# A change to a kernel

A Trainium2 kernel in raw Bass for eight cores. Each change is traced through the code before it is run; then its result is given, and at the end why.

## The inputs

From the reference program:

~~~python
D_MODEL = 1024
BATCH = 16
SEQ = 2048
DEPTH = 2
DEC_BATCH = 8
DEC_SEQ = 16
PAST_LEN = 2048
CHUNK = 64
Q_BLOCK = 128
A_HEADS = 4
A_HALF_DIM = 64
A_QK_DIM = 2 * A_HALF_DIM
A_V_DIM = 2 * A_HALF_DIM
A_WIDTH = A_HEADS * A_V_DIM
LAMBDA_INIT_0 = 0.2
N_BUCKETS = 32
MAX_DISTANCE = 128
B_GROUPS = 4
B_GROUP_DIM = 128
B_WIDTH = B_GROUPS * B_GROUP_DIM
B_CHUNK = 128
L0_SIZES = [A_HEADS * A_QK_DIM, A_HEADS * A_QK_DIM, A_WIDTH, A_WIDTH, B_WIDTH, B_WIDTH, B_WIDTH]
L0_SPLITS = [int(s) for s in np.cumsum(L0_SIZES)[:-1]]
L0_IN = int(sum(L0_SIZES))
C_WIDTH = D_MODEL
CONV_WIDTH = 31
L1_IN = 3 * C_WIDTH
RMS_EPS = 1e-6
LN_EPS = 1e-5
def setup_inputs(seed: int = 0) -> dict:
    key = jax.random.key(seed)
    ks = jax.random.split(key, 26)
    def nrm(k, shape, s):
        return jax.random.normal(k, shape, jnp.float32) * s
    return {
        "x_prompt": nrm(ks[0], (BATCH, SEQ, D_MODEL), 1.0),
        "x_sample": nrm(ks[1], (DEC_BATCH, DEC_SEQ, D_MODEL), 1.0),
        "cache_k0": nrm(ks[2], (DEC_BATCH, PAST_LEN, A_HEADS, A_QK_DIM), 1.0),
        "cache_v0": nrm(ks[3], (DEC_BATCH, PAST_LEN, A_HEADS, A_V_DIM), 1.0),
        "state_conv1": nrm(ks[4], (DEC_BATCH, CONV_WIDTH - 1, C_WIDTH), 0.5),
        "rel_bias": nrm(ks[5], (N_BUCKETS, A_HEADS), 0.5),
        "norm_g0": 1.0 + nrm(ks[6], (D_MODEL,), 0.02),
        "w_in0": nrm(ks[7], (D_MODEL, L0_IN), D_MODEL ** -0.5),
        "lambda_q1": nrm(ks[8], (A_HALF_DIM,), 0.1),
        "lambda_k1": nrm(ks[9], (A_HALF_DIM,), 0.1),
        "lambda_q2": nrm(ks[10], (A_HALF_DIM,), 0.1),
        "lambda_k2": nrm(ks[11], (A_HALF_DIM,), 0.1),
        "subln_g0": 1.0 + nrm(ks[12], (A_V_DIM,), 0.02),
        "gv_ln_g0": 1.0 + nrm(ks[13], (B_GROUPS, B_GROUP_DIM), 0.02),
        "gv_ln_b0": nrm(ks[14], (B_GROUPS, B_GROUP_DIM), 0.02),
        "w_s0": nrm(ks[15], (B_GROUPS, B_CHUNK, B_CHUNK), B_CHUNK ** -0.5),
        "b_s0": 1.0 + nrm(ks[16], (B_GROUPS, B_CHUNK), 0.1),
        "w_out0": nrm(ks[17], (A_WIDTH + B_WIDTH, D_MODEL), (A_WIDTH + B_WIDTH) ** -0.5),
        "norm_g1": 1.0 + nrm(ks[18], (D_MODEL,), 0.02),
        "w_in1": nrm(ks[19], (D_MODEL, L1_IN), D_MODEL ** -0.5),
        "w_dw1": nrm(ks[20], (CONV_WIDTH, C_WIDTH), CONV_WIDTH ** -0.5),
        "b_dw1": nrm(ks[21], (C_WIDTH,), 0.02),
        "conv_ln_g1": 1.0 + nrm(ks[22], (C_WIDTH,), 0.02),
        "conv_ln_b1": nrm(ks[23], (C_WIDTH,), 0.02),
        "w_out1": nrm(ks[24], (C_WIDTH, D_MODEL), C_WIDTH ** -0.5),
        "final_g": 1.0 + nrm(ks[25], (D_MODEL,), 0.02),
    }
~~~

## The kernel

This version passes the check below. Parts that the changes do not touch are left out, as marked.

~~~python
import math
from contextlib import ExitStack
import numpy as np
import concourse.bass as bass
import concourse.mybir as mybir
from concourse.bass_utils import run_bass_kernel_spmd
F32 = mybir.dt.float32
BF16 = mybir.dt.bfloat16
AF = mybir.ActivationFunctionType
ALU = mybir.AluOpType
AX = mybir.AxisListType
NCORES = 8
D = 1024
SEQ = 2048
NTILE = SEQ // 128
NT = 33
SAMPLE = 4
NSAMPLE = 16
NEG = -80000.0
GC = 0.7978845608028654
P_BANKS = ("pA", "pB")
S_BANKS = ("pS0", "pS1", "pM")
NPT = 5
PITCH = SEQ + 32
class Seen:
    def __init__(self, engine):
        self.engine = engine
        self.value = {}
    def wait_ge(self, sem, value):
        if value > self.value.get(id(sem), 0):
            self.value[id(sem)] = value
            self.engine.wait_ge(sem, value)
def prompt_tile(n):
    return n if n < SAMPLE else n - 1
def seq_of(n):
    return prompt_tile(n) // NTILE
def rows_of(n):
    t = prompt_tile(n) % NTILE
    return slice(t * 128, (t + 1) * 128)
def blocks_of(n):
    return 17 if n == SAMPLE else prompt_tile(n) % NTILE + 1
def width_of(n):
    return NSAMPLE if n == SAMPLE else 128
def key_slot(n, j):
    if n == SAMPLE or seq_of(n) == 0:
        return j
    return 16 if j == 0 else j - 1
def position(t):
    return t if t < SAMPLE else t + 1
def make_groups():
    groups, t = [[SAMPLE, position(0)]], 1
    for size in (4, 4, 4, 3, 4, 4, 4, 4):
        groups.append([position(k) for k in range(t, t + size)])
        t += size
    return groups
GROUPS = make_groups()
NG = len(GROUPS)
ENDS = [0, 4, NG - 1]
def tiles_of(g):
    return GROUPS[g]
def offset_of(g, i):
    return sum(width_of(n) for n in GROUPS[g][:i])
def tokens_of(g):
    return offset_of(g, len(GROUPS[g]))
def number_of(g, i):
    return sum(len(x) for x in GROUPS[:g]) + i
def segments(g):
    if g == 0:
        return [(2, 0, 0, NSAMPLE), (0, 0, NSAMPLE, 128)]
    t = prompt_tile(GROUPS[g][0])
    return [(t // NTILE, t % NTILE * 128, 0, tokens_of(g))]
def segments_upto(s):
    return sum(len(segments(k // 8)) for k in range(s % 3, s + 1, 3))
def ends_sequence(g):
    return g in ENDS
def kept_rows(g):
    return NSAMPLE if g == 0 else 30
def work_order():
    out = [("X", n, 0) for n in range(3)]
    out.extend([("A0", 0, 0), ("SETB", 0, 0), ("A0c", 0, 0), ("A0b", 0, 0), ("A0", 1, 0), ("A0c", 1, 0), ("A0b", 1, 0)])
    out.extend((k, n, 0) for k in ("K", "V", "Q") for n in range(2))
    out.extend((k, 0, 0) for k in ("G2", "SETN", "G2b", "G1", "SETW", "G2c", "SETC", "G0", "G1b", "G2d", "G3", "ZV"))
    out.append(("QK", 0, (0, 0)))
    for n in range(NT):
# ... lines 85 to 128 left out
        if n == NT - 1:
            beside = [("PREP", 0, 0), ("N1L", 0, 0), ("N1L", 0, 1), ("POST", n - 1, 3), ("FIN", n - 1, 0), ("FINb", n - 1, 0)]
            beside.extend([("CW", 0, 0), ("N1", 0, 0), ("N1L", 1, 0), ("N1", 0, 1), ("N1L", 1, 1), ("OT", n - 1, 0), ("G4", n, 0), ("G4b", n, 0)])
            beside.extend([("NB", 0, 0), ("W1B", 0, 0), ("CW", 0, 1), ("N1", 1, 0), ("N1L", 1, 2), ("NB", 0, 1), ("O", n - 1, 0), ("CW", 0, 2), ("N1", 1, 1)])
            beside.extend([("N1L", 1, 3), ("NB", 1, 0), ("O", n - 1, 1), ("CW", 0, 3), ("N1", 1, 2), ("NB", 1, 1), ("CW", 0, 4), ("N1", 1, 3), ("NB", 1, 2)])
            beside.extend([("CW", 0, 5), ("CW", 0, 6), ("CW", 0, 7), ("NB", 1, 3)])
        slots = spread(beside, n)
        nq = len(chunks(n))
        for h in range(4):
            for q in range(nq):
                out.extend(slots[h * nq + q])
                if h > 0 and q == min(1, nq - 1):
                    out.append(("POST", n, h - 1))
                if q + 1 < nq:
                    out.append(("QK", n, (h, q + 1)))
                elif h < 3:
                    out.append(("QK", n, (h + 1, 0)))
                elif n + 1 < NT:
                    out.append(("QK", n + 1, (0, 0)))
            out.append(("PV", n, h))
    last = NT - 1
    out.extend([("POST", last, 3), ("FIN", last, 0)])
    closing = {0: [("ONES", 0, 0)], 1: [("FINb", last, 0)], 3: [("OT", last, 0)], 4: [("O", last, 0), ("O", last, 1), ("WO1", 0, 0)], 6: [("PASS2", 0, 0), ("WO1", 1, 0)], 8: [("WO1", 2, 0)], 9: [("WO1", 3, 0)]}
    late = {
        4: [("P2A", 0), ("P2A", 1), ("P2C", 0)],
        5: [("P2A", 2), ("P2C", 1), ("P2B", 0), ("P2A", 3), ("P2C", 2), ("P2B", 1)],
        6: [("P2A", 4), ("P2C", 3), ("P2B", 2), ("P2A", 5), ("P2C", 4), ("P2B", 3)],
        7: [("P2A", 6), ("P2C", 5), ("P2B", 4), ("P2A", 7), ("P2C", 6), ("P2B", 5), ("XT", 0)],
        8: [("P2C", 7), ("P2B", 6), ("P2B", 7), ("XT", 1), ("TL", (0, 0)), ("TL", (0, 1)), ("XT", 2)],
        9: [("TL", (1, 0)), ("TL", (1, 1)), ("XT", 3), ("TL", (2, 0))],
        10: [("TL", (2, 1)), ("TL", (3, 0)), ("TL", (3, 1))],
    }
    steps = [(g, c) for g in range(NG) for c in range(8)]
    for s in range(len(steps) + 18):
        g, c = s // 8, s % 8
        norms, tails = [], []
        for gg, key in ((g - 1, c), (g - 2, c + 8)):
            if 0 <= gg < NG:
                for kind, x in late.get(key, []):
                    i = x[0] if kind == "TL" else x
                    if kind in ("XT", "TL") and i >= len(tiles_of(gg)):
                        continue
                    if kind == "XT":
                        out.append((kind, gg, x))
                    elif kind == "TL":
                        tails.append((kind, gg, x))
                    else:
                        norms.append((kind, gg, x))
        def tail():
            if tails:
                out.append(tails.pop(0))
                _, gg, (i, j) = out[-1]
                if j == 1:
                    out.append(("TF", gg, i))
        half = len(norms) if c == 0 else (len(norms) + 1) // 2
        if s < len(steps):
            out.extend([("PB", g, c), ("PA", g, c)])
        out.extend(closing.get(s, []))
        out.extend(norms[:half])
        if c != 7:
            tail()
        if s < len(steps):
            out.append(("PG", g, c))
            if 0 < g < NG - 1:
                if 4 <= c < 4 + len(tiles_of(g + 1)):
                    out.append(("NB", g + 1, c - 4))
                if 2 <= c < 2 + len(tiles_of(g + 1)):
                    out.append(("N1", g + 1, c - 2))
                if c < len(tiles_of(g + 1)):
                    out.append(("N1L", g + 1, c))
        out.extend(norms[half:])
        tail()
        if 3 <= s < len(steps) + 3:
            out.append(("CV", *steps[s - 3]))
        if 4 <= s < len(steps) + 4:
            out.append(("ST", *steps[s - 4]))
            if steps[s - 4][1] == 7:
                out.append(("P2S", steps[s - 4][0], 0))
        while tails:
            tail()
        if c == 7 and s < len(steps) and ends_sequence(g):
            out.extend([("TRU", g, 0), ("TRU", g, 1)])
    return out
def spread(beside, n):
    cost = dict.fromkeys(("K", "V", "Q", "G0", "G1", "G2", "G3", "O"), 28)
    cost.update({"A0b": 8, "OT": 8, "NB": 8, "G4": 4})
    total = sum(cost.get(p[0], 0) for p in beside)
    nq = len(chunks(n))
    pv = 2 * blocks_of(n)
    first = max(0, (total / 4 + pv) / nq - pv)
    share = [first if q == 0 else (total / 4 - first) / (nq - 1) for q in range(nq)] if nq > 1 else [total / 4]
    slots, room, used = [], 0, 0
    rest = list(beside)
    for k in range(4 * nq):
        room += share[k % nq]
        mine = []
        while rest and (k == 4 * nq - 1 or used + cost.get(rest[0][0], 0) / 2 <= room):
            used += cost.get(rest[0][0], 0)
            mine.append(rest.pop(0))
        slots.append(mine)
    return slots
def score_pieces():
    return [(n, h, q) for n in range(NT) for h in range(4) for q in range(len(chunks(n)))]
def count_uses(order):
    used = dict.fromkeys(("pA", "pB", "pS0", "pS1", "pM", "pO0", "pO1", "pT"), 0)
    table = {}
    turn = {"P": 0, "S": 0, "T": 0}
    def use(key, bank):
        table[key] = (bank, used[bank])
        used[bank] += 1
    for piece in order:
        kind, n, x = piece
        if kind in ("A0b", "OT", "NB", "G4"):
            use(piece, "pT")
        elif kind in ("K", "V", "Q", "G0", "G1", "G2", "G3", "O"):
# ... lines 244 to 275 left out
def halves(n, q):
    j0, j1 = chunks(n)[q]
    cut = max(j0, j1 - 256 // width_of(n))
    return [(cut, j1)] + ([(j0, cut)] if cut > j0 else [])
def chunks(n):
    nb = blocks_of(n)
    step = 512 // width_of(n)
    return [(max(0, j - step), j) for j in range(nb, 0, -step)]
def build_program():
    nc = bass.Bass("TRN2", target_bir_lowering=False)
    st = ExitStack()
    def din(name, shape, dt=F32):
        return nc.dram_tensor(name, shape, dt, kind="ExternalInput")
    def dout(name, shape):
        return nc.dram_tensor(name, shape, F32, kind="ExternalOutput")
# ... lines 291 to 329 left out
    gd_d = nc.dram_tensor("gd_scr", [4, 384], F32)
    x1_d = nc.dram_tensor("x1_scr", [33, 128, D], F32)
    u_d = nc.dram_tensor("u_scr", [3, D, PITCH], BF16)
    def sem(name):
        return st.enter_context(nc.semaphore(name))
    def ps(name, shape, dt):
        return st.enter_context(nc.psum_tensor(name, shape, dt))
    def sb(name, shape, dt):
        return st.enter_context(nc.sbuf_tensor(name, shape, dt))
    cache = ExitStack()
    KS = cache.enter_context(nc.sbuf_tensor("KS", [128, 4, 17 * 128], BF16))
    VS = cache.enter_context(nc.sbuf_tensor("VS", [128, 17, 4, 130], BF16))
    cache.close()
    setup = ExitStack()
    def sbs(name, shape):
        return setup.enter_context(nc.sbuf_tensor(name, shape, F32))
# ... lines 346 to 351 left out
    flipb = setup.enter_context(nc.sbuf_tensor("flipb", [128, 128], BF16))
    nearb = setup.enter_context(nc.sbuf_tensor("nearb", [128, 2, 4, 128], BF16))
    scb = setup.enter_context(nc.sbuf_tensor("scb", [128, 8, 31], BF16))
    zero = setup.enter_context(nc.sbuf_tensor("zero", [128, 8, 32], BF16))
# ... lines 356 to 358 left out
    cols = sb("cols", [128, 5, 8], F32)
    nhalf = sb("nhalf", [128, 8], F32)
    stt = sb("stt", [128, 64], F32)
    layer0 = ExitStack()
    def sb0(name, shape, dt):
        return layer0.enter_context(nc.sbuf_tensor(name, shape, dt))
# ... lines 365 to 367 left out
    KT = sb0("KT", [128, 4, 17 * 128], BF16)
    VA = sb0("VA", [128, 17, 4, 130], BF16)
    PT = sb0("PT", [128, NPT, 2, 512], BF16)
    BT = sb0("BT", [128, 4, 2, 128], BF16)
    BTS = sb0("BTS", [128, 4, 2, NSAMPLE], BF16)
# ... lines 373 to 375 left out
    ZU = sb0("ZU", [128, 512], BF16)
    ZVB = sb0("ZVB", [128, 512], BF16)
    SGB = sb0("SGB", [128, 512], BF16)
    SGA = sb0("SGA", [128, 2, 512], BF16)
# ... lines 380 to 383 left out
    T = sb0("T", [128, 7, 512], F32)
# ... lines 385 to 389 left out
    def sb1(name, shape, dt):
        return layer1.enter_context(nc.sbuf_tensor(name, shape, dt))
    cw = sb1("cw", [128, 8, 4, 8, 32], BF16)
    w1b = sb1("w1b", [128, 3, 8, 256], BF16)
    XN = sb1("XN", [128, 2, 8, 512], BF16)
# ... lines 395 to 406 left out
    SG = sb1("SG", [128, 2, 8, 512], BF16)
    yb = sb1("yb", [128, 2, 8, 512], BF16)
    ysq = sb1("ysq", [128, 2, 512], BF16)
    mr = sb1("mr", [128, 3, 512], F32)
    t1 = sb1("t1", [128, 3, 512], F32)
# ... lines 412 to 417 left out
    pT_ = transposes.enter_context(nc.psum_tensor("pT_", [128, 1024], BF16))
# ... lines 419 to 422 left out
    NLAM = stt[:, 5:6]
# ... lines 424 to 465 left out
    mean2, std, inv_std, centered, normed, silu, c_ready = (sem(n) for n in ("mean2", "std", "inv_std", "centered", "normed", "silu", "c_ready"))
# ... lines 467 to 469 left out
    def complete(*key):
        b, k = uses[key]
        return full[b], k + 1
    def copied(*key):
        b, k = uses[key]
        return out[b], k + 1
    def free(*key):
        b, k = uses[key]
        return out[b], k
    def x_loads(n):
        return 16 * (n // 4 + 1)
    def projections_done(at):
        at.wait_ge(*complete("G3", NT - 1, 0))
    def attention_done(at):
        projections_done(at)
        at.wait_ge(pv_done, 8 * NT)
    def layer0_done(at):
        attention_done(at)
        for slot in range(4):
            at.wait_ge(x1_kept[slot], 16 * len(range(slot, NT, 4)))
        at.wait_ge(k_kept, 16 * NT)
        at.wait_ge(v_kept, 16 * NT)
        at.wait_ge(gv_kept, 16)
    tile_at = [(g, i) for g in range(NG) for i in range(len(tiles_of(g)))]
    def step_of(g, c):
        return 8 * g + c
    def piece_before(kind, g, c, back):
        s = step_of(g, c) - back
        return (kind, s // 8, s % 8) if s >= 0 else None
    def kv_slot(kind, n):
        return (0 if kind == "K" else 1) + (5 if n == 1 else 0)
    def runs(ap):
        return ap.rearrange("p dt e -> p (dt e)").rearrange("p (a e) -> p a e", e=1024)
    def bcast_rows(t, n):
        return bass.AP(t, 0, [[0, 128], [1, n]])
    def tensor_program(pe):
        at = Seen(pe)
        def input_of(n):
            return oT if n == 1 else xnT
        def project(piece, j):
            b = uses[piece][0]
            at.wait_ge(w0_in[j], 16)
            at.wait_ge(*copied("A0b", piece[1], 0))
            at.wait_ge(*free(*piece))
            for dt in range(8):
                mm = pe.matmul(bank[b][:, :], input_of(piece[1])[:, dt, :], w0[:, j, dt, :], start=dt == 0, stop=dt == 7)
            mm.then_inc(full[b], 1)
        def transpose8(piece, source):
            at.wait_ge(*free(*piece))
            for a in range(8):
                tr = pe.transpose(pT_[:, a * 128 : (a + 1) * 128], source[:, a * 128 : (a + 1) * 128], idb[:, :])
            tr.then_inc(full["pT"], 1)
        def project_transposed(piece, j):
            b = uses[piece][0]
            at.wait_ge(w0_in[j], 16)
            at.wait_ge(*copied("A0b", piece[1], 0))
            at.wait_ge(*free(*piece))
            for h in range(4):
                for dt in range(8):
                    mm = pe.matmul(bank[b][:, h * 128 : (h + 1) * 128], w0[:, j, dt, h * 128 : (h + 1) * 128], input_of(piece[1])[:, dt, :], start=dt == 0, stop=dt == 7)
            mm.then_inc(full[b], 1)
        columns = {"V": 2, "G0": 3, "G1": 4, "G2": 5, "G3": 6}
        for piece in order:
# ... lines 533 to 624 left out
            elif kind in ("PB", "PA", "PG"):
# ... lines 626 to 628 left out
                at.wait_ge(*((w1a_in[s], 32) if x < 6 else (w1b_in[s], 16)))
                at.wait_ge(*copied("NB", n, len(tiles_of(n)) - 1))
                at.wait_ge(*free(*piece))
                for dt in range(8):
# ... lines 633 to 635 left out
            elif kind == "CV":
# ... lines 637 to 647 left out
                mm.then_inc(full[b], 1)
            elif kind == "ST":
                Tn = tokens_of(n)
                at.wait_ge(ones_ready, 1)
                at.wait_ge(*copied("CV", n, x))
                at.wait_ge(*free("ST", n, "m"))
                mm = pe.matmul(bank["pO0"][:, 0:Tn], onesb[:, :], yb[:, n % 2, x, 0:Tn], start=x == 0, stop=x == 7)
                if x == 7:
                    mm.then_inc(full["pO0"], 1)
                at.wait_ge(*free("ST", n, "s"))
                mm = pe.matmul(bank["pO1"][:, 0:Tn], onesb[:, :], ysq[:, x % 2, 0:Tn], start=x == 0, stop=x == 7)
                if x == 7:
                    mm.then_inc(full["pO1"], 1)
            elif kind == "TRU":
                n_o = kept_rows(n)
                at.wait_ge(uo_ready, 8 * (ENDS.index(n) + 1))
                at.wait_ge(idf1_in, 16)
                at.wait_ge(*free(*piece))
                for cc in range(4):
                    tr = pe.transpose(bank["pM"][0:n_o, cc * 128 : (cc + 1) * 128], uo[:, x * 4 + cc, 0:n_o], idf1[:, :])
                tr.then_inc(full["pM"], 1)
            elif kind == "TL":
                i, j = x
                w = width_of(tiles_of(n)[i])
                at.wait_ge(c_ready, 8 * n + 8)
                at.wait_ge(wo1_in[j], 32)
                at.wait_ge(*free(*piece))
                b = uses[piece][0]
                for ct in range(8):
                    mm = pe.matmul(bank[b][0:w, :], yb[:, n % 2, ct, offset_of(n, i) : offset_of(n, i) + w], wo1[:, j, ct, :], start=ct == 0, stop=ct == 7)
                mm.then_inc(full[b], 1)
    def scalar_program(act):
        at = Seen(act)
        for piece in order:
            kind, n, x = piece
            if kind == "A0":
                at.wait_ge(x_in[n % 4], x_loads(n))
# ... lines 685 to 687 left out
                at.wait_ge(o_sq, 4 * (n - 2) if n > 2 else 0)
                act.activation(out=xs[:, :], in_=xg[:, n % 4, :], func=AF.Square, accum_out=stt[:, 8 + 2 * (n % 2) : 9 + 2 * (n % 2)]).then_inc(sumsq, 1)
            elif kind in ("K", "V"):
                b = uses[piece][0]
                at.wait_ge(*complete(*piece))
                if n > 1:
                    at.wait_ge(zu_ready, n)
                act.activation(out=T[:, kv_slot(kind, n), :], in_=bank[b][:, :], func=AF.Copy).then_inc(out[b], 1)
            elif kind == "Q":
                b = uses[piece][0]
# ... lines 698 to 704 left out
            elif kind == "SETC":
                at.wait_ge(lam_prod, 4)
                act.activation(out=stt[:, 2:4], in_=stt[:, 0:2], func=AF.Exp).then_inc(lam_exp, 1)
            elif kind in ("G0", "G3"):
                b = uses[piece][0]
# ... lines 710 to 713 left out
                elif n > 0:
                    at.wait_ge(*copied("G3", n - 1, 0))
                act.activation(out=T[:, 4, :], in_=bank[b][:, :], func=AF.Tanh, scale=0.5).then_inc(gate_tanh, 1)
            elif kind in ("G1", "G2"):
                b = uses[piece][0]
# ... lines 719 to 728 left out
                act.activation(out=T[:, ta, :], in_=bank[b][:, :], func=AF.Copy)
                act.activation(out=T[:, tb_, :], in_=bank[b][:, :], func=AF.Square).then_inc(out[b], 1)
            elif kind == "G1b":
                at.wait_ge(zu_poly, n + 1)
                act.activation(out=T[:, 1, :], in_=T[:, 1, :], func=AF.Tanh, scale=GC).then_inc(zu_tanh, 1)
            elif kind == "G2b":
                at.wait_ge(gv_poly, n + 1)
                act.activation(out=T[:, 3, :], in_=T[:, 3, :], func=AF.Tanh, scale=GC).then_inc(gv_tanh, 1)
            elif kind == "QK":
                h, q = x
# ... lines 739 to 743 left out
                for k, (j0, j1) in enumerate(halves(n, q)):
                    b = uses[(*piece, k)][0]
                    e = (j1 - j0) * 2 * w
                    at.wait_ge(*complete(*piece, k))
                    act.activation(out=PT[:, p % NPT, k, 0:e], in_=bank[b][:, 0:e], func=AF.Exp, scale=0.125).then_inc(out[b], 1)
            elif kind == "FIN":
                w = width_of(n)
                at.wait_ge(o_ms, n)
                at.wait_ge(*complete("A0b", min(n + 2, NT - 1), 0))
                for h in range(4):
                    at.wait_ge(*copied("PV", n, h))
                    r = slice(h * 128, (h + 1) * 128)
                    act.activation(out=xs[0:w, r], in_=T[0:w, 5 + n % 2, r], func=AF.Square, accum_out=stt[0:w, 36 + h : 37 + h]).then_inc(o_sq, 1)
            elif kind == "N1":
                k = number_of(n, x)
                projections_done(at)
                at.wait_ge(x1_in[k % 2], 16 * (k // 2 + 1))
                if k >= 2:
                    at.wait_ge(*complete("NB", *tile_at[k - 2]))
                at.wait_ge(x1_rstd, k - 1 if k > 1 else 0)
                act.activation(out=xs1[:, k % 2, :], in_=x1n[:, k % 2, :], func=AF.Square, accum_out=stt[:, 44 + 2 * (k % 2) : 45 + 2 * (k % 2)]).then_inc(x1_sumsq, 1)
            elif kind == "PASS2":
                layer0_done(at)
            elif kind == "PB":
                Tn = tokens_of(n)
                attention_done(at)
                at.wait_ge(*complete(*piece))
                if piece_before("PA", n, x, 2):
                    at.wait_ge(*copied(*piece_before("PA", n, x, 2)))
                act.activation(out=tb[:, x % 2, 0:Tn], in_=bank["pA"][:, 0:Tn], func=AF.Tanh, scale=0.5).then_inc(out["pA"], 1)
            elif kind == "PG":
                Tn = tokens_of(n)
                at.wait_ge(*complete(*piece))
                if n >= 2:
                    at.wait_ge(c_ready, 8 * (n - 2) + x + 1)
                act.activation(out=SG[:, n % 2, x, 0:Tn], in_=bank["pS0"][:, 0:Tn], func=AF.Silu).then_inc(out["pS0"], 1)
            elif kind == "CV":
                Tn = tokens_of(n)
                at.wait_ge(*complete(*piece))
                if n >= 2:
                    at.wait_ge(*complete("TL", n - 2, (len(tiles_of(n - 2)) - 1, 1)))
                at.wait_ge(o_sq, 4 * NT)
                act.activation(out=yb[:, n % 2, x, 0:Tn], in_=bank["pS1"][:, 0:Tn], func=AF.Identity, bias=cols[:, 2, x : x + 1])
                act.activation(out=ysq[:, x % 2, 0:Tn], in_=bank["pS1"][:, 0:Tn], func=AF.Square, bias=cols[:, 2, x : x + 1]).then_inc(out["pS1"], 1)
            elif kind == "P2S":
                Tn = tokens_of(n)
                at.wait_ge(full["pO0"], n + 2)
                at.wait_ge(eps_ready, 1)
                at.wait_ge(normed, 8 * n)
                act.activation(out=mr[:, 0, 0:Tn], in_=bank["pO0"][:, 0:Tn], func=AF.Copy, scale=1.0 / 1024)
                act.activation(out=mr[:, 2, 0:Tn], in_=bank["pO0"][:, 0:Tn], func=AF.Square, scale=1.0 / 1024).then_inc(out["pO0"], 1)
                at.wait_ge(*copied("ST", n, "s"))
                act.activation(out=mr[:, 1, 0:Tn], in_=mr[:, 1, 0:Tn], func=AF.Sqrt, bias=stt[:, 56:57]).then_inc(std, 1)
            elif kind == "P2C":
                Tn = tokens_of(n)
                k = step_of(n, x)
                a = t1[:, k % 3, 0:Tn]
                at.wait_ge(normed, k + 1)
                act.activation(out=a, in_=a, func=AF.Silu, scale=cols[:, 3, x : x + 1], bias=cols[:, 4, x : x + 1]).then_inc(silu, 1)
            elif kind == "TF":
                k = number_of(n, x)
                w = width_of(tiles_of(n)[x])
                at.wait_ge(*copied("TL", n, (x, 1)))
                at.wait_ge(fin_sumsq, k)
                at.wait_ge(fin_rstd, k - 1 if k > 1 else 0)
                act.activation(out=junk1[0:w, :], in_=xt[0:w, k % 4, :], func=AF.Square, accum_out=stt[0:w, 48 + 2 * (k % 2) : 49 + 2 * (k % 2)]).then_inc(fin_sumsq, 1)
    def vector_program(dve):
        at = Seen(dve)
        at.wait_ge(idf_in, 16)
        dve.tensor_copy(idb[:, :], idf[:, :]).then_inc(idb_ready, 1)
        for piece in order:
# ... lines 815 to 818 left out
            elif kind == "A0b":
                at.wait_ge(cols_in, 16)
                at.wait_ge(*complete(*piece))
                if n > 1:
                    at.wait_ge(*complete("G3", n - 1, 0))
                dve.tensor_tensor((oT if n == 1 else xnT)[:, :, :], pT_[:, :].rearrange("p (a b) -> p a b", a=8), cols[:, 0, :].unsqueeze(2).to_broadcast([128, 8, 128]), ALU.mult).then_inc(out["pT"], 1)
            elif kind == "K":
                at.wait_ge(*copied(*piece))
# ... lines 827 to 837 left out
            elif kind == "SETB":
                at.wait_ge(rb_in, 48)
                dve.tensor_tensor(rb8[:, :], rbt[:, :], rb15[:, :], ALU.subtract).then_inc(bias_prep, 1)
                at.wait_ge(bias_prep, 1)
                dve.tensor_scalar(rb8[:, :], rb8[:, :], 8.0, None, ALU.mult).then_inc(bias_prep, 1)
# ... lines 843 to 860 left out
            elif kind == "SETC":
# ... lines 862 to 871 left out
                at.wait_ge(lam_exp, 1)
                dve.tensor_tensor(stt[:, 4:5], stt[:, 3:4], stt[:, 2:3], ALU.subtract).then_inc(lam_ready, 1)
                at.wait_ge(lam_ready, 1)
                dve.tensor_scalar(NLAM, stt[:, 4:5], -0.2, None, ALU.add).then_inc(lam_ready, 1)
# ... lines 876 to 894 left out
            elif kind == "G2c":
# ... lines 896 to 901 left out
                at.wait_ge(gv_mean2, n + 1)
                dve.scalar_tensor_tensor(stt[:, 20:24], stt[:, 20:24], 1.0 / 128, stt[:, 24:28], ALU.mult, ALU.subtract).then_inc(gv_var, 1)
            elif kind == "G2d":
                at.wait_ge(gv_rstd, n + 1)
# ... lines 906 to 920 left out
            elif kind == "POST":
# ... lines 922 to 926 left out
                if n > 0:
                    at.wait_ge(*copied("PV", n - 1, x))
                dve.reciprocal(stt[0:w, r0 : r0 + 2], bank[b][0:w, 128:259:130]).then_inc(o_recip, 1)
                at.wait_ge(o_recip, 4 * n + x + 1)
                dve.tensor_tensor(stt[0:w, r0 + 1 : r0 + 2], stt[0:w, r0 + 1 : r0 + 2], stt[0:w, 5:6], ALU.mult).then_inc(o_lam, 1)
# ... lines 932 to 958 left out
            elif kind == "N1":
                k = number_of(n, x)
                at.wait_ge(x1_rstd, k + 1)
                dve.tensor_scalar(xs1[:, k % 2, :], x1n[:, k % 2, :], stt[:, 45 + 2 * (k % 2) : 46 + 2 * (k % 2)], None, ALU.mult).then_inc(x1_scaled, 1)
            elif kind == "NB":
                w = width_of(tiles_of(n)[x])
                at.wait_ge(*complete(*piece))
                if n >= 2:
                    at.wait_ge(*complete("PG", n - 2, 7))
                dve.tensor_tensor(XN[:, n % 2, :, offset_of(n, x) : offset_of(n, x) + w], pT_[:, :].rearrange("p (a b) -> p a b", a=8)[:, :, 0:w], cols[:, 1, :].unsqueeze(2).to_broadcast([128, 8, w]), ALU.mult).then_inc(out["pT"], 1)
            elif kind == "PASS2":
                layer0_done(at)
            elif kind == "PA":
                Tn = tokens_of(n)
                s = step_of(n, x)
                at.wait_ge(*complete(*piece))
                at.wait_ge(*copied("PB", n, x))
                if ends_sequence(n):
                    n_o = kept_rows(n)
                    e = NSAMPLE if n == 0 else Tn
                    if n > 0:
                        at.wait_ge(*complete("TRU", ENDS[ENDS.index(n) - 1], 1))
                    dve.scalar_tensor_tensor(uo[:, x, 0:n_o], tb[:, x % 2, e - n_o : e], 1.0, bank["pB"][:, e - n_o : e], ALU.add, ALU.mult).then_inc(uo_ready, 1)
                if s >= 3:
                    at.wait_ge(u_kept[s % 3], 16 * segments_upto(s - 3))
                dve.scalar_tensor_tensor(u[:, s % 3, 0:Tn], tb[:, x % 2, 0:Tn], 1.0, bank["pB"][:, 0:Tn], ALU.add, ALU.mult).then_inc(out["pB"], 1)
            elif kind == "P2S":
                Tn = tokens_of(n)
                at.wait_ge(full["pO1"], n + 2)
                at.wait_ge(*copied("ST", n, "m"))
                R_ = mr[:, 1, 0:Tn]
                dve.scalar_tensor_tensor(R_, bank["pO1"][:, 0:Tn], 1.0 / 1024, mr[:, 2, 0:Tn], ALU.mult, ALU.subtract).then_inc(out["pO1"], 1)
                at.wait_ge(std, n + 1)
                dve.reciprocal(R_, R_).then_inc(inv_std, 1)
            elif kind == "P2A":
                Tn = tokens_of(n)
                k = step_of(n, x)
                a = t1[:, k % 3, 0:Tn]
                at.wait_ge(c_ready, k - 2 if k > 2 else 0)
                at.wait_ge(*copied("ST", n, "m"))
                dve.tensor_tensor(a, yb[:, n % 2, x, 0:Tn], mr[:, 0, 0:Tn], ALU.subtract).then_inc(centered, 1)
                at.wait_ge(inv_std, n + 1)
                at.wait_ge(centered, k + 1)
                dve.tensor_tensor(a, a, mr[:, 1, 0:Tn], ALU.mult).then_inc(normed, 1)
            elif kind == "P2B":
                Tn = tokens_of(n)
                k = step_of(n, x)
                at.wait_ge(silu, k + 1)
                at.wait_ge(*copied("PG", n, x))
                dve.tensor_tensor(yb[:, n % 2, x, 0:Tn], t1[:, k % 3, 0:Tn], SG[:, n % 2, x, 0:Tn], ALU.mult).then_inc(c_ready, 1)
            elif kind == "TRU":
                n_o = kept_rows(n)
                at.wait_ge(*complete(*piece))
                at.wait_ge(c1_kept, 16 * ENDS.index(n))
                dve.tensor_scalar(cst[0:n_o, x * 512 : (x + 1) * 512], bank["pM"][0:n_o, :], 0.5, None, ALU.mult).then_inc(out["pM"], 1)
            elif kind == "TL":
                i, j = x
                k = number_of(n, i)
                w = width_of(tiles_of(n)[i])
                xv = xt[0:w, k % 4, j * 512 : (j + 1) * 512]
                at.wait_ge(xt_in[k % 4], 16 * (k // 4 + 1))
                at.wait_ge(*complete(*piece))
                b = uses[piece][0]
                dve.tensor_tensor(xv, xv, bank[b][0:w, :], ALU.add).then_inc(out[b], 1)
            elif kind == "TF":
                k = number_of(n, x)
                w = width_of(tiles_of(n)[x])
                at.wait_ge(fin_rstd, k + 1)
                at.wait_ge(fgb_in, 16)
                at.wait_ge(*copied("TL", n, (x, 1)))
                c = 49 + 2 * (k % 2)
                dve.scalar_tensor_tensor(xt[0:w, k % 4, :], xt[0:w, k % 4, :], stt[0:w, c : c + 1], fgb[0:w, :], ALU.mult, ALU.mult).then_inc(y_ready, 1)
            elif kind == "ZV":
                at.wait_ge(gv_ln, n + 1)
                if n > 0:
                    at.wait_ge(*complete("G4", n - 1, 0))
                dve.tensor_copy(ZVB[:, :], T[:, 3, :]).then_inc(zv_ready, 1)
    def gpsimd_program(pool):
        at = Seen(pool)
# ... lines 1038 to 1049 left out
        for piece in order:
# ... lines 1051 to 1124 left out
            elif kind == "W1":
                at.wait_ge(pv_done, 8 * (SAMPLE + 1))
                at.wait_ge(halo_kept, 48)
                s, part = (1, 0, 2)[n // 2], slice(3 * (n % 2), 3 * (n % 2) + 3)
                pool.dma_start(out=runs(w1a[:, s, :, :])[:, part, :], in_=w1av[s, :, part, :]).then_inc(w1a_in[s], 16)
            elif kind == "PREP":
                projections_done(at)
# ... lines 1132 to 1136 left out
            elif kind == "CW":
# ... lines 1138 to 1141 left out
                op.then_inc(cw_ready, 1)
            elif kind == "N1":
                k = number_of(n, x)
                c = 44 + 2 * (k % 2)
                ss, rs = stt[:, c : c + 1], stt[:, c + 1 : c + 2]
                at.wait_ge(x1_sumsq, k + 1)
                at.wait_ge(x1_scaled, k - 1 if k > 1 else 0)
                pool.tensor_scalar(rs, ss, 1.0 / 1024, 1e-6, ALU.mult, ALU.add).then_inc(x1_ms, 1)
                at.wait_ge(x1_ms, k + 1)
                pool.tensor_tensor(rs, rs, nhalf[:, 0:1], ALU.pow).then_inc(x1_rstd, 1)
            elif kind == "WO1":
                projections_done(at)
                at.wait_ge(*complete("O", NT - 1, 1))
                j, part = n // 2, slice(2 * (n % 2), 2 * (n % 2) + 2)
                pool.dma_start(out=runs(wo1[:, j, :, :])[:, part, :], in_=wout1_d.ap()[j].rearrange("a p e -> p a e")[:, part, :]).then_inc(wo1_in[j], 16)
            elif kind == "ONES":
                attention_done(at)
                pool.memset(onesb[:, :], 1.0).then_inc(ones_ready, 1)
            elif kind == "XT":
                k = number_of(n, x)
                tile = tiles_of(n)[x]
                w = width_of(tile)
                if k >= 4:
                    at.wait_ge(y_kept[k % 4], 16 * (k // 4))
                pool.dma_start(out=xt[0:w, k % 4, :], in_=x1_d.ap()[tile, 0:w, :]).then_inc(xt_in[k % 4], 16)
            elif kind == "TF":
                k = number_of(n, x)
                w = width_of(tiles_of(n)[x])
                c = 48 + 2 * (k % 2)
                ss, rs = stt[0:w, c : c + 1], stt[0:w, c + 1 : c + 2]
# ... lines 1172 to 1176 left out
    def sync_program(sp):
        at = Seen(sp)
# ... lines 1179 to 1181 left out
        sp.dma_start(out=idf[:, :], in_=cid_d.ap()).then_inc(idf_in, 16)
        sp.dma_start(out=cols[:, :, :], in_=cols_d.ap()).then_inc(cols_in, 16)
        for n in range(2):
            sp.dma_start(out=xg[:, n, :], in_=x_d.ap()[0, rows_of(n), :]).then_inc(x_in[n], 16)
# ... lines 1186 to 1196 left out
        for piece in order:
# ... lines 1198 to 1236 left out
            elif kind == "PASS2":
                layer0_done(at)
                sp.dma_start(out=idf1[:, :], in_=cid_d.ap()).then_inc(idf1_in, 16)
                sp.dma_start(out=fgb[:, :], in_=bcast_rows(fg_d, 1024)).then_inc(fgb_in, 16)
            elif kind == "N1L":
                k = number_of(n, x)
                tile = tiles_of(n)[x]
                projections_done(at)
                at.wait_ge(x1_kept[tile % 4], x_loads(tile))
                at.wait_ge(x1_scaled, k - 1 if k > 1 else 0)
                sp.dma_start(out=x1n[:, k % 2, :], in_=x1_d.ap()[tile]).then_inc(x1_in[k % 2], 16)
            elif kind == "PA":
                s = step_of(n, x)
                at.wait_ge(*copied(*piece))
                for q, t0, c0, w in segments(n):
                    sp.dma_start(out=u_d.ap()[q, x * 128 : (x + 1) * 128, 32 + t0 : 32 + t0 + w], in_=u[:, s % 3, c0 : c0 + w]).then_inc(u_kept[s % 3], 16)
            elif kind == "PG":
                s = step_of(n, x)
                attention_done(at)
                at.wait_ge(halo_kept, 48)
                at.wait_ge(u_kept[s % 3], 16 * segments_upto(s))
                if s >= 3:
                    at.wait_ge(*complete(*piece_before("CV", n, x, 3)))
                first = 0
                for q, t0, _, w in segments(n):
                    for j in range(4):
                        sp.dma_start(
                            out=U4[32 * j : 32 * j + 32, s % 3, :, first : first + w + 28],
                            in_=bass.AP(u_d, (q * D + x * 128) * PITCH + t0 + 1 + j, [[PITCH, 32], [32 * PITCH, 4], [1, w + 28]]),
                        ).then_inc(u4_in[s % 3], 16)
                    first += w + 28
            elif kind == "TF":
                k = number_of(n, x)
                tile = tiles_of(n)[x]
                at.wait_ge(y_ready, k + 1)
                if tile == SAMPLE:
                    sp.dma_start(out=ys_d.ap(), in_=xt[0:NSAMPLE, k % 4, :]).then_inc(y_kept[k % 4], 16)
                else:
                    sp.dma_start(out=y_d.ap()[seq_of(tile), rows_of(tile), :], in_=xt[:, k % 4, :]).then_inc(y_kept[k % 4], 16)
            elif kind == "TRU" and x == 1:
                at.wait_ge(*copied("TRU", n, 0))
                at.wait_ge(*copied("TRU", n, 1))
                if n == 0:
                    sp.dma_start(out=c1s_d.ap()[14:30, :], in_=cst[0:NSAMPLE, :]).then_inc(c1_kept, 16)
# ... lines 1281 to 1287 left out
        for slot in range(4):
            at.wait_ge(y_kept[slot], 16 * len(range(slot, NT, 4)))
    block = st.enter_context(nc.Block())
    block.tensor(tensor_program)
# ... lines 1292 to 1327 left out
_PROG = {}
def kernel(x_prompt, x_sample, cache_k0, cache_v0, state_conv1, rel_bias, norm_g0, w_in0,
# ... lines 1330 to 1368 left out
    R = res.results
# ... lines 1370 to 1382 left out
~~~

## The check

Each version is built for the chip and then run in the instruction-level simulator with its race detector on. The run must end, and the outputs must be finite and agree with the reference within bounds. A version can fail by a data race, a semaphore race, a deadlock, NaN or inf, wrong values, a read of memory that it has not written, or a refusal by the build. The simulator fills memory that was never written with NaN and refuses most reads of bytes that still belong to an earlier tile.

## Change 1, to the kernel above

~~~diff
--- before.py
+++ after.py
@@ -150,7 +150,7 @@
     out.extend([("POST", last, 3), ("FIN", last, 0)])
     closing = {0: [("ONES", 0, 0)], 1: [("FINb", last, 0)], 3: [("OT", last, 0)], 4: [("O", last, 0), ("O", last, 1), ("WO1", 0, 0)], 6: [("PASS2", 0, 0), ("WO1", 1, 0)], 8: [("WO1", 2, 0)], 9: [("WO1", 3, 0)]}
     late = {
-        4: [("P2A", 0), ("P2A", 1), ("P2C", 0)],
+        4: [("P2R", 0), ("P2A", 0), ("P2A", 1), ("P2C", 0)],
         5: [("P2A", 2), ("P2C", 1), ("P2B", 0), ("P2A", 3), ("P2C", 2), ("P2B", 1)],
         6: [("P2A", 4), ("P2C", 3), ("P2B", 2), ("P2A", 5), ("P2C", 4), ("P2B", 3)],
         7: [("P2A", 6), ("P2C", 5), ("P2B", 4), ("P2A", 7), ("P2C", 6), ("P2B", 5), ("XT", 0)],
@@ -159,8 +159,17 @@
         10: [("TL", (2, 1)), ("TL", (3, 0)), ("TL", (3, 1))],
     }
     steps = [(g, c) for g in range(NG) for c in range(8)]
-    for s in range(len(steps) + 18):
-        g, c = s // 8, s % 8
+    scaled_later = []
+    def tail(tails):
+        if tails:
+            out.append(tails.pop(0))
+            _, g, (i, j) = out[-1]
+            if j == 0 and scaled_later:
+                out.append(scaled_later.pop(0))
+            if j == 1:
+                out.append(("TF", g, i))
+                scaled_later.append(("TFb", g, i))
+    for s, (g, c) in enumerate(steps):
         norms, tails = [], []
         for gg, key in ((g - 1, c), (g - 2, c + 8)):
             if 0 <= gg < NG:
@@ -174,40 +183,59 @@
                         tails.append((kind, gg, x))
                     else:
                         norms.append((kind, gg, x))
-        def tail():
-            if tails:
-                out.append(tails.pop(0))
-                _, gg, (i, j) = out[-1]
-                if j == 1:
-                    out.append(("TF", gg, i))
         half = len(norms) if c == 0 else (len(norms) + 1) // 2
-        if s < len(steps):
-            out.extend([("PB", g, c), ("PA", g, c)])
+        out.extend([("PB", g, c), ("PA", g, c)])
         out.extend(closing.get(s, []))
         out.extend(norms[:half])
         if c != 7:
-            tail()
-        if s < len(steps):
-            out.append(("PG", g, c))
-            if 0 < g < NG - 1:
-                if 4 <= c < 4 + len(tiles_of(g + 1)):
-                    out.append(("NB", g + 1, c - 4))
-                if 2 <= c < 2 + len(tiles_of(g + 1)):
-                    out.append(("N1", g + 1, c - 2))
-                if c < len(tiles_of(g + 1)):
-                    out.append(("N1L", g + 1, c))
+            tail(tails)
+        out.append(("PG", g, c))
+        if 0 < g < NG - 1:
+            if 4 <= c < 4 + len(tiles_of(g + 1)):
+                out.append(("NB", g + 1, c - 4))
+            if 2 <= c < 2 + len(tiles_of(g + 1)):
+                out.append(("N1", g + 1, c - 2))
+            if c < len(tiles_of(g + 1)):
+                out.append(("N1L", g + 1, c))
         out.extend(norms[half:])
-        tail()
-        if 3 <= s < len(steps) + 3:
+        tail(tails)
+        if s >= 3:
             out.append(("CV", *steps[s - 3]))
-        if 4 <= s < len(steps) + 4:
+        if s >= 4:
             out.append(("ST", *steps[s - 4]))
             if steps[s - 4][1] == 7:
                 out.append(("P2S", steps[s - 4][0], 0))
         while tails:
-            tail()
-        if c == 7 and s < len(steps) and ends_sequence(g):
+            tail(tails)
+        if c == 7 and ends_sequence(g) and g < NG - 1:
             out.extend([("TRU", g, 0), ("TRU", g, 1)])
+    e, p = NG - 1, NG - 2
+    out.extend([("CV", e, 5), ("ST", e, 4), ("P2C", p, 7), ("P2B", p, 6), ("P2B", p, 7), ("CV", e, 6), ("ST", e, 5), ("XT", p, 1), ("XT", p, 2), ("CV", e, 7), ("ST", e, 6)])
+    tails = [("TL", p, (i, j)) for i in range(len(tiles_of(p))) for j in range(2)]
+    tail(tails)
+    out.extend([("ST", e, 7), ("P2S", e, 0)])
+    tail(tails)
+    out.extend([("TRU", e, 0), ("XT", p, 3), ("TRU", e, 1)])
+    tail(tails)
+    for part in range(2):
+        out.append(("P2R", e, part))
+        chain = []
+        for x in range(10):
+            chain.extend([(k, e, 8 * part + x - back) for k, back in (("P2A", 0), ("P2C", 1), ("P2B", 2)) if 0 <= x - back < 8])
+        for m, piece in enumerate(chain):
+            out.append(piece)
+            if m % 3 == 2:
+                tail(tails)
+            if part == 0 and m in (11, 17):
+                out.append(("XT", e, m // 6 - 1))
+        while tails:
+            tail(tails)
+        if part == 0:
+            out.extend([("XT", e, 2), scaled_later.pop(0), ("XT", e, 3)])
+        tails = [("TL", e, (2 * part + i, j)) for i in range(2) for j in range(2)]
+    while tails:
+        tail(tails)
+    out.extend(scaled_later)
     return out
 def spread(beside, n):
     cost = dict.fromkeys(("K", "V", "Q", "G0", "G1", "G2", "G3", "O"), 28)
@@ -493,6 +521,8 @@
     tile_at = [(g, i) for g in range(NG) for i in range(len(tiles_of(g)))]
     def step_of(g, c):
         return 8 * g + c
+    def columns(g, part):
+        return slice(256 * part, 256 * part + 256) if g == NG - 1 else slice(0, tokens_of(g))
     def piece_before(kind, g, c, back):
         s = step_of(g, c) - back
         return (kind, s // 8, s % 8) if s >= 0 else None
@@ -669,7 +699,7 @@
             elif kind == "TL":
                 i, j = x
                 w = width_of(tiles_of(n)[i])
-                at.wait_ge(c_ready, 8 * n + 8)
+                at.wait_ge(c_ready, 8 * n + (16 if n == NG - 1 and i >= 2 else 8))
                 at.wait_ge(wo1_in[j], 32)
                 at.wait_ge(*free(*piece))
                 b = uses[piece][0]
@@ -792,14 +822,18 @@
                 at.wait_ge(normed, 8 * n)
                 act.activation(out=mr[:, 0, 0:Tn], in_=bank["pO0"][:, 0:Tn], func=AF.Copy, scale=1.0 / 1024)
                 act.activation(out=mr[:, 2, 0:Tn], in_=bank["pO0"][:, 0:Tn], func=AF.Square, scale=1.0 / 1024).then_inc(out["pO0"], 1)
+                if n == NG - 1:
+                    act.activation(out=stt[:, 58:59], in_=stt[:, 56:57], func=AF.Sqrt)
                 at.wait_ge(*copied("ST", n, "s"))
                 act.activation(out=mr[:, 1, 0:Tn], in_=mr[:, 1, 0:Tn], func=AF.Sqrt, bias=stt[:, 56:57]).then_inc(std, 1)
+                if n == NG - 1:
+                    act.activation(out=stt[:, 59:60], in_=stt[:, 56:57], func=AF.Silu)
             elif kind == "P2C":
-                Tn = tokens_of(n)
+                cut = columns(n, x // 8)
                 k = step_of(n, x)
-                a = t1[:, k % 3, 0:Tn]
+                a = t1[:, k % 3, cut]
                 at.wait_ge(normed, k + 1)
-                act.activation(out=a, in_=a, func=AF.Silu, scale=cols[:, 3, x : x + 1], bias=cols[:, 4, x : x + 1]).then_inc(silu, 1)
+                act.activation(out=a, in_=a, func=AF.Silu, scale=cols[:, 3, x % 8 : x % 8 + 1], bias=cols[:, 4, x % 8 : x % 8 + 1]).then_inc(silu, 1)
             elif kind == "TF":
                 k = number_of(n, x)
                 w = width_of(tiles_of(n)[x])
@@ -988,24 +1022,27 @@
                 at.wait_ge(*copied("ST", n, "m"))
                 R_ = mr[:, 1, 0:Tn]
                 dve.scalar_tensor_tensor(R_, bank["pO1"][:, 0:Tn], 1.0 / 1024, mr[:, 2, 0:Tn], ALU.mult, ALU.subtract).then_inc(out["pO1"], 1)
+            elif kind == "P2R":
+                cut = columns(n, x)
                 at.wait_ge(std, n + 1)
-                dve.reciprocal(R_, R_).then_inc(inv_std, 1)
+                dve.reciprocal(mr[:, 1, cut], mr[:, 1, cut]).then_inc(inv_std, 1)
             elif kind == "P2A":
-                Tn = tokens_of(n)
+                cut = columns(n, x // 8)
                 k = step_of(n, x)
-                a = t1[:, k % 3, 0:Tn]
-                at.wait_ge(c_ready, k - 2 if k > 2 else 0)
-                at.wait_ge(*copied("ST", n, "m"))
-                dve.tensor_tensor(a, yb[:, n % 2, x, 0:Tn], mr[:, 0, 0:Tn], ALU.subtract).then_inc(centered, 1)
-                at.wait_ge(inv_std, n + 1)
+                a = t1[:, k % 3, cut]
+                if n < NG - 1:
+                    at.wait_ge(c_ready, k - 2 if k > 2 else 0)
+                    at.wait_ge(*copied("ST", n, "m"))
+                    dve.tensor_tensor(a, yb[:, n % 2, x % 8, cut], mr[:, 0, cut], ALU.subtract).then_inc(centered, 1)
+                at.wait_ge(inv_std, n + 1 + x // 8)
                 at.wait_ge(centered, k + 1)
-                dve.tensor_tensor(a, a, mr[:, 1, 0:Tn], ALU.mult).then_inc(normed, 1)
+                dve.tensor_tensor(a, a, mr[:, 1, cut], ALU.mult).then_inc(normed, 1)
             elif kind == "P2B":
-                Tn = tokens_of(n)
+                cut = columns(n, x // 8)
                 k = step_of(n, x)
                 at.wait_ge(silu, k + 1)
-                at.wait_ge(*copied("PG", n, x))
-                dve.tensor_tensor(yb[:, n % 2, x, 0:Tn], t1[:, k % 3, 0:Tn], SG[:, n % 2, x, 0:Tn], ALU.mult).then_inc(c_ready, 1)
+                at.wait_ge(*copied("PG", n, x % 8))
+                dve.tensor_tensor(yb[:, n % 2, x % 8, cut], t1[:, k % 3, cut], SG[:, n % 2, x % 8, cut], ALU.mult).then_inc(c_ready, 1)
             elif kind == "TRU":
                 n_o = kept_rows(n)
                 at.wait_ge(*complete(*piece))
@@ -1020,7 +1057,7 @@
                 at.wait_ge(*complete(*piece))
                 b = uses[piece][0]
                 dve.tensor_tensor(xv, xv, bank[b][0:w, :], ALU.add).then_inc(out[b], 1)
-            elif kind == "TF":
+            elif kind == "TFb":
                 k = number_of(n, x)
                 w = width_of(tiles_of(n)[x])
                 at.wait_ge(fin_rstd, k + 1)
@@ -1154,6 +1191,13 @@
                 at.wait_ge(*complete("O", NT - 1, 1))
                 j, part = n // 2, slice(2 * (n % 2), 2 * (n % 2) + 2)
                 pool.dma_start(out=runs(wo1[:, j, :, :])[:, part, :], in_=wout1_d.ap()[j].rearrange("a p e -> p a e")[:, part, :]).then_inc(wo1_in[j], 16)
+            elif kind == "P2A" and n == NG - 1:
+                cut = columns(n, x // 8)
+                k = step_of(n, x)
+                a = t1[:, k % 3, cut]
+                at.wait_ge(c_ready, k - 2 if k > 2 else 0)
+                at.wait_ge(*copied("ST", n, "m"))
+                pool.tensor_tensor(a, yb[:, n % 2, x % 8, cut], mr[:, 0, cut], ALU.subtract).then_inc(centered, 1)
             elif kind == "ONES":
                 attention_done(at)
                 pool.memset(onesb[:, :], 1.0).then_inc(ones_ready, 1)
@@ -1265,7 +1309,7 @@
                             in_=bass.AP(u_d, (q * D + x * 128) * PITCH + t0 + 1 + j, [[PITCH, 32], [32 * PITCH, 4], [1, w + 28]]),
                         ).then_inc(u4_in[s % 3], 16)
                     first += w + 28
-            elif kind == "TF":
+            elif kind == "TFb":
                 k = number_of(n, x)
                 tile = tiles_of(n)[x]
                 at.wait_ge(y_ready, k + 1)
~~~

### Trace

1. The hunks in order:
 - `late[4]` gains `("P2R", 0)`.
 - `tail` moves out of the loop. It now emits `TF` after j=1 and a deferred `TFb` at the next j=0, through `scaled_later`.
 - The loop covers only real steps (72). A hand-written epilogue replaces the 18 extra ones. The last TRU moves there, and group 8 is normalised in two column halves (x 0..15).
 - `columns(g, part)` is added in `build_program`.
 - PE `TL` waits 72 or 80 on `c_ready` for group 8.
 - ACT P2S gets dummy Sqrt and Silu writes to `stt` 58 and 59. P2C uses `cut`.
 - DVE: the reciprocal becomes `P2R`, P2A loses its subtract for group 8, P2B uses `cut`, and `TF` becomes `TFb`.
 - Pool gets the subtract for group 8, with `centered`.
 - SP stores y at `TFb`.

2. Sizes. GROUPS gives 2,4,4,4,3,4,4,4,4 tiles, so NG=9, e=8, p=7. Tile numbers: group 4 has 14..16, group 5 17..20, group 6 21..24, group 7 25..28, group 8 29..32. Group 8 has 512 tokens, so `slice(256*part, 256*part+256)` covers it exactly. Tiles i=0,1 lie in half 0 and i=2,3 in half 1.

3. Is every piece still emitted? At s=71 the loop has issued CV(8,4), ST(8,3) and, for group 7, keys 4..7: P2A 0..7, P2C 0..6, P2B 0..5, XT 0. Group 6 ends with key 10 at s=66. The epilogue supplies CV 5..7, ST 4..7, P2S(8), P2C(7,7), P2B(7,6..7), XT(7,1..3), all eight TL of 7, the TRU pair, and group 8. Nothing is lost or doubled.

4. `ysq` has two slots and ACT's CV has no direct wait for ST(x-2). The epilogue keeps CV5, ST4, CV6, ST5, CV7, ST6, ST7. ACT writes slot 0 for x=6 after `complete("CV")`, and PE issued that CV after ST4. The Trainium skill says matmuls complete in program order, so ST4 has read the slot.

5. TFb pairing. TL(0,1) of a group pushes TFb 0, TL(1,0) pops it, and the last tile's TFb is popped by the next group's TL(0,0). In the epilogue the first tail pops TFb(6,3), the third TFb(7,0). In chain part 0, tails fall at m=2,5,8,11,14: TL(1,1), (2,0) pops TFb 1, (2,1), (3,0) pops TFb 2, (3,1) pushes TFb 3. The explicit `scaled_later.pop(0)` then finds TFb(7,3). Part 1 and the final loop pop TFb(8,0..2), and `out.extend(scaled_later)` adds TFb(8,3). The order of k is monotone, as `y_ready, k + 1` needs.

6. Can a deferred store deadlock XT, which waits `y_kept[k % 4], 16 * (k // 4)`, that is, tile k-4? XT entries are emitted before the tails of their step, so key 8 puts XT 1 and 2 ahead of TL(0,0).
 - XT(1,2)=4 needs tile 0, popped at TL(0,(1,0)).
 - XT(1,3)=5 needs tile 1, popped at TL(1,(0,0)) in key 8; XT 3 is in key 9.
 - XT(5,2)=19 needs tile 15, popped at TL(4,(2,0)). XT(5,3)=20 needs tile 16, popped in key 8.
 - XT(7,3)=28 needs tile 24, which the first epilogue tail pops earlier.
 - XT(8,0)=29 at m=11 needs 25; XT(8,1)=30 at m=17 needs 26; XT(8,2) needs 27, popped at m=11; XT(8,3)=32 needs 28, whose TFb stands just before it.
All wait on earlier pieces.

7. Does the delay break the `stt` columns, two slots by k%2? Pool's TF waits are partly left out. Independently, TFb(k-2) is issued on DVE after TL(k-1,0) and before TL(k,1). ACT's TF(k) waits for that last add, and Pool's TF(k) needs ACT's sum. The Trainium skill calls the VectorE queue strict FIFO, though that alone is not a completion claim. Ordering of the rs overwrite rests on the later DVE instruction's completion or on the unseen wait, and the delay never carries TFb(k-2) past TL(k,1), so the relation that held before still holds.

8. `centered` now has two incrementers. Could Pool's increment for k=64 satisfy DVE's wait for 64 at k=63? Pool first waits `copied("ST", 8, "m")`, which ACT raises after `at.wait_ge(normed, 8 * n)` = 64. `normed` 64 means DVE's multiply at k=63 finished, hence its `centered` wait was met by its own 64 increments. Pool alone increments from 65 to 80. No shared wait remains.

9. `t1` slots for group 8. Pool k=64 writes slot 1 and waits `c_ready` 62, so P2B k=61 has read it. For k=72, slot 0, it waits 70, covering k=69. DVE lost `c_ready` and ST waits there, but its multiply waits `centered, k + 1`, downstream of both. ACT waits `normed`, and P2B waits `silu, k + 1`; counts end at 80 in each.
The Pool operands are `yb`, `mr`, `t1`, all SBUF; no PSUM operand reaches GpSimd. `yb` columns were complete before ST "m", and P2B of half 0 rewrites only 0:256 while half 1 reads 256:512.

10. Chain liveness: at iteration x the pieces are P2A x, P2C x-1, P2B x-2. Pool's P2A x needs P2B x-3, emitted in iteration x-1. TF on Pool between subtractions needs an add and a Square issued earlier. Every wait looks backward, so no cycle appears.

11. `mr[:, 1]` and `inv_std`. P2S(n) is emitted at step 8n+11, c=3 of the next group; P2R follows at c=4, ahead of P2A 0. P2R waits `std, n + 1`. For group 8, counts are 9 and 10, matching `n + 1 + x // 8`. The second reciprocal touches 256:512, disjoint from half 0 readers. The next P2S overwrites only after `copied("ST", n, "m")`, which carries `normed` 8n.

12. PE TL on group 8 waits 72 for i<2: exactly P2B x=0..7; 80 for the rest. Weights and bank counts follow the order list. The bank choice inside `count_uses` is left out; `free` counts come from the same list as PE's order. TRU(8) stands after ST 7, waits `uo_ready` 24, and no later PA overwrites `uo`.

13. Remaining names. `tensor_program` has a local dict `columns`, which shadows the function only there, where no printed line calls it. `stt` 58 and 59 lie inside 64 columns; the source 56 is covered by `eps_ready` in the same branch, and no printed line reads 58 or 59. Scale and bias index `x % 8`. No buffer grows.

14. The riskiest new access is Pool's `centered` increment and `t1` write, shared with DVE. It is closed by `at.wait_ge(c_ready, k - 2 ...)` and `at.wait_ge(*copied("ST", n, "m"))`. The unseen bank table and Pool TF waits leave a small doubt. No printed line gives a failure, so a pass is expected.

Verdict before the run: it passes the check (chance of passing: 86 in 100).

### Result

The version passed the check.

## Why change 1 passed

A near version deadlocked:

~~~text
DeadlockException: Deadlock detected!
simulate(): machine quiescent with 5 timeline(s) still parked — deadlock:
  Core 0: DVE waits for PL, PL waits for SP, SP waits for DVE.
  Core 0: DVE is stuck at I-23349 (EventSemaphore, just before kernel.py:1039): centered (Sem240) is 72 and must be >= 73. PL I-25144 (TensorTensor, kernel.py:1200) would add 1, but comes 3 instructions after I-25141, where PL is stuck; 7 more instructions would add to it.
[cut]
~~~

From that version to this one:

~~~diff
--- before.py
+++ after.py
@@ -227,10 +227,10 @@
             if m % 3 == 2:
                 tail(tails)
-            if m % 6 == 5 and 0 <= m // 6 - 1 + 0 < 2 and part == 0:
+            if part == 0 and m in (11, 17):
                 out.append(("XT", e, m // 6 - 1))
         while tails:
             tail(tails)
         if part == 0:
-            out.extend([("XT", e, 2), ("XT", e, 3)])
+            out.extend([("XT", e, 2), scaled_later.pop(0), ("XT", e, 3)])
         tails = [("TL", e, (2 * part + i, j)) for i in range(2) for j in range(2)]
     while tails:
~~~

The tightest place is the `y_kept` loop across Pool, SP and DVE at the seam between the two halves of group 8. Pool's `("XT", e, 3)` is k = 32, so it waits for `y_kept[0]` to reach 16 * 8 = 128. That needs the store of number 28, which SP issues only after `y_ready` reaches 29, and DVE raises that in `TFb(7, 3)`. In this version `scaled_later.pop(0)` emits that piece directly before `("XT", e, 3)`, so every link lies earlier in the order.

The near version lacks the pop; its other differing line picks the same m, 11 and 17. There `TFb(7, 3)` stays queued until `TL(8, (0, 0))`, at m = 2 of the second chain. DVE first meets `P2A` x = 8, whose `centered` wait is 64 + 8 + 1 = 73, the value in the message. Pool's subtraction for it stands behind the stuck XT, and the "7 more instructions" are x = 9 to 15. The message does not print Pool's own wait; that it is the `y_kept` wait is likely, since PL waits for SP and SP for DVE.

The deciding rule comes from the code: each engine's program follows the piece list, so a wait that rests only on pieces emitted earlier cannot close a loop. In the near version the wait rested on a later piece, behind DVE work that needed Pool.

On a chip. No chip run of this version is shown, and a pass in the simulator leaves that open.

The trace in hindsight. The forecast was right. Step 6 decided it: it took XT(8,3) as 32, needing 28, "whose TFb stands just before it", and step 5 showed that the explicit pop finds TFb(7,3). The near run confirms that this placement matters. Step 14 named Pool's `centered` increment as riskiest instead; its count was sound.

Step 7 has one false case: "TFb(k-2) is issued on DVE after TL(k-1,0)". For k = 30, TFb(28) is the explicit pop and comes before TL(8,(0,0)), number 29. Its other bound, before TL(k,1), holds. Step 7 also leaned on Pool's left-out TF lines, and step 12 on the left-out bank table; the pass settles both doubts for the simulator only.

To carry over. When a store is deferred through a queue that a later piece pops, check each load that reuses the store's slot, especially where one loop ends and the next begins. Emit the deferred piece before that load, not after work that waits on the load's engine.
